# A change to a kernel

A Trainium2 kernel in raw Bass. Each change is traced through the code before it is run; then its result is given, and at the end why.

## The inputs

From the reference program:

~~~python
D_MODEL = 1024
BATCH = 1
SEQ = 256
DEPTH = 2
CONV_WIDTH = D_MODEL // 2
CONV_HEAD_DIM = 64
N_CONV_HEADS = CONV_WIDTH // CONV_HEAD_DIM
CONV_K = 3
SSM_WIDTH = D_MODEL - CONV_WIDTH
SSM_GROUP = 16
SSM_GROUPS = SSM_WIDTH // SSM_GROUP
SSM_STATE = 64
MIX_WIDTH = CONV_WIDTH + SSM_WIDTH
IN_COLS = 3 * CONV_WIDTH + SSM_WIDTH
D_FF = ((8 * D_MODEL // 3 + 127) // 128) * 128
PLE_DIM = 256
EPS = 1e-6
DT_MIN = 1e-3
DT_MAX = 1e-1
kernel_name = "hymba_style_conv_s5_macaron_trunk"
~~~

The reference program's inputs, by name, type and shape:

~~~text
x: float32 [1, 256, 1024]
p: float32 [2, 1, 256, 256]
ffn1_norm: float32 [2, 1024]
ffn1_w_gate: float32 [2, 1024, 2816]
ffn1_w_up: float32 [2, 1024, 2816]
ffn1_w_down: float32 [2, 2816, 1024]
mix_norm: float32 [2, 1024]
w_in: float32 [2, 1024, 2048]
conv_w: float32 [2, 3, 512]
conv_b: float32 [2, 512]
ssm_A_re: float32 [2, 32, 64]
ssm_A_im: float32 [2, 32, 64]
ssm_B_re: float32 [2, 32, 64, 16]
ssm_B_im: float32 [2, 32, 64, 16]
ssm_C_re: float32 [2, 32, 16, 64]
ssm_C_im: float32 [2, 32, 16, 64]
ssm_D: float32 [2, 32, 16]
ssm_log_dt: float32 [2, 32]
glu_w: float32 [2, 512, 512]
glu_b: float32 [2, 512]
conv_out_norm: float32 [2, 512]
ssm_out_norm: float32 [2, 512]
w_out: float32 [2, 1024, 1024]
ffn2_norm: float32 [2, 1024]
ffn2_w_gate: float32 [2, 1024, 2816]
ffn2_w_up: float32 [2, 1024, 2816]
ffn2_w_down: float32 [2, 2816, 1024]
ple_norm: float32 [2, 1024]
ple_w_gate: float32 [2, 1024, 1024]
ple_w_proj: float32 [2, 256, 1024]
final_norm: float32 [1024]
~~~

## The kernel

This version passes the check below. Parts that the changes do not touch are left out, as marked.

~~~python
import math
from contextlib import ExitStack
import concourse.bass as bass
from concourse import mybir
F32 = mybir.dt.float32
F32R = mybir.dt.float32r
I32 = mybir.dt.int32
ALU = mybir.AluOpType
ACT = mybir.ActivationFunctionType
P = 128
D = 1024
SEQ = 256
DEPTH = 2
NT = SEQ // P
KD = D // P
CW = D // 2
NCH = CW // P
FF = 2816
FC = 256
NFC = FF // FC
# ... lines 21 to 23 left out
SLOTS = 3
# ... lines 25 to 42 left out
V_CW, V_CB, V_GB, V_GA, V_GS = 32, 44, 48, 52, 56
# ... lines 44 to 67 left out
def trunk(nc, x, p, ffn1_norm, ffn1_w_gate, ffn1_w_up, ffn1_w_down, mix_norm, w_in, conv_w, conv_b,
# ... lines 69 to 71 left out
    with ExitStack() as ctx:
        def sb(name, shape, dt=F32):
            return ctx.enter_context(nc.sbuf_tensor(name, shape, dt))
        def sem(name):
            return ctx.enter_context(nc.semaphore(name))
        ps = ctx.enter_context(nc.psum_tensor("ps", [P, 8, 512], F32))
# ... lines 78 to 80 left out
        xres = sb("xres", [P, NT, D])
        uH = sb("uH", [P, KD, SEQ], F32R)
        uL = sb("uL", [P, KD, SEQ], F32R)
# ... lines 84 to 90 left out
        pvT = sb("pvT", [P, DEPTH, P])
# ... lines 92 to 94 left out
        ident = sb("ident", [P, P])
        ones = sb("ones", [P, P])
# ... lines 97 to 99 left out
        rs = sb("rs", [P, NT])
# ... lines 101 to 107 left out
        sil = bufB[:, 0:512].rearrange("p (t c) -> p t c", t=NT)
# ... lines 109 to 123 left out
        pvec0 = ctmp[:, 0:P]
# ... lines 125 to 157 left out
        yq = lambda h: yg(h).rearrange("p g (k q c) -> p g q k c", k=T, q=4)
        by_group = lambda a: a.rearrange("p (g x) -> p g x", g=2)
        zgq = zgT.rearrange("p (h e) (c k) -> p h k e c", h=2, k=T)
# ... lines 161 to 167 stand in the diff
        vec0_ld, vec_ld, bc_ld, fin_ld, stored = (sem(n) for n in ("vec0_ld", "vec_ld", "bc_ld", "fin_ld", "stored"))
        consts = sem("consts")
        pv_full, pvt_ps, pvt_done = sem("pv_full"), sem("pvt_ps"), sem("pvt_done")
        pvt0_ps, pvt0_done = sem("pvt0_ps"), sem("pvt0_done")
        x_ready = sem("x_ready")
        xt_ps, tg_done, uh_done, ul_done = sem("xt_ps"), sem("tg_done"), sem("uh_done"), sem("ul_done")
        ssq_done, rs_done = sem("ssq_done"), sem("rs_done")
        gu_t0, sil_done, hid_done, down_t0 = sem("gu_t0"), sem("sil_done"), sem("hid_done"), sem("down_t0")
        ht_turned, hh_done, hl_done, acc_t0 = sem("ht_turned"), sem("hh_done"), sem("hl_done"), sem("acc_t0")
        ct_ps, ct_done, pt_ps, pth_done = sem("ct_ps"), sem("ct_done"), sem("pt_ps"), sem("pth_done")
        ptl_done, hgb_done = sem("ptl_done"), sem("hgb_done")
        ssm_ready, et_ps, et_done = sem("ssm_ready"), sem("et_ps"), sem("et_done")
        etd_done, eti_done = sem("etd_done"), sem("eti_done")
        kt_ps, kt_done = sem("kt_ps"), sem("kt_done")
        kc_ps, kc_done, kc_full, taps_done = sem("kc_ps"), sem("kc_done"), sem("kc_full"), sem("taps_done")
        rsx_done, ems_done, z_out, u4a_done, u4d_done = (
            sem("rsx_done"), sem("ems_done"), sem("z_out"), sem("u4a_done"), sem("u4d_done"))
        du_ps, dle_done = sem("du_ps"), sem("dle_done")
        diag_done, rsb_ps, rsb_done, us_done = sem("diag_done"), sem("rsb_ps"), sem("rsb_done"), sem("us_done")
        c_out, cv_done = sem("c_out"), sem("cv_done")
        dl_ps, rot_in, scan_done, rot_out, s_done, y_ps = (
            sem("dl_ps"), sem("rot_in"), sem("scan_done"), sem("rot_out"), sem("s_done"), sem("y_ps"))
        convd_done, sq_done, sqs_done, st_ps, msy_done, rsy_done = (
            sem("convd_done"), sem("sq_done"), sem("sqs_done"), sem("st_ps"), sem("msy_done"),
            sem("rsy_done"))
        yh_done, yl_done, xa_done = sem("yh_done"), sem("yl_done"), sem("xa_done")
        ysq_done, cub_done, tanh_done, zg_done = sem("ysq_done"), sem("cub_done"), sem("tanh_done"), sem("zg_done")
        zt_ps, ze_done, zgh_done, zgl_done, s0_done = (
            sem("zt_ps"), sem("ze_done"), sem("zgh_done"), sem("zgl_done"), sem("s0_done"))
        glu_h0, th2_done, yy_done = sem("glu_h0"), sem("th2_done"), sem("yy_done")
        pp_done, gate_done, gx_done = sem("pp_done"), sem("gate_done"), sem("gx_done")
        pool_link, dve_link, fin_done, passed = sem("pool_link"), sem("dve_link"), sem("fin_done"), sem("passed")
        fin_x, fin_ms, fin_act, last_half = sem("fin_x"), sem("fin_ms"), sem("fin_act"), sem("last_half")
        PER_SLOT = UNITS // SLOTS
        FFN_BASE = (U_FFN1, U_FFN2)
        def rs_at(l, m):
            return l * 3 + (1, None, 2, 3)[m]
        def used(l, n):
            return l * UNITS + n + 1 + SLOTS
        def placed_act(l, h):
            return l * sum(UA) + sum(UA[:h + 1])
        def placed_dve(l, h):
# ... lines 210 to 215 stand in the diff
        def vectors(engine, l, part=slice(None)):
            rows = [(V_NORM[0], ffn1_norm), (V_NORM[1], mix_norm), (V_NORM[2], ffn2_norm), (V_NORM[3], ple_norm),
                    (V_CB, conv_b), (V_GB, glu_b), (V_GA, conv_out_norm), (V_GS, ssm_out_norm)]
            views = [(pvec[row:row + v.shape[1] // P, :], vec(v, l)) for row, v in rows]
            views.append((pvec[V_CW:V_CW + 3 * NCH, :], conv_w[bass.ds(l, 1)].rearrange("o j (k p) -> (o j k) p", p=P)))
            for row, v in ((V_AR, ssm_A_re), (V_AI, ssm_A_im)):
                views.append((pvec[row:row + NB, :], v[bass.ds(l, 1)].rearrange("o (b g) p -> (o b) (g p)", g=2)))
            views.append((ldt[V_LDT:V_LDT + NB, :], ssm_log_dt[bass.ds(l, 1)].rearrange("o (b g) -> (o b) g", g=2)))
            views.append((pvec[V_D:V_D + NB, 96:128], ssm_D[bass.ds(l, 1)].rearrange("o (b g) h -> (o b) (g h)", g=2)))
            for dst, src in views[part]:
                engine.dma_start(dst, src).then_inc(vec_ld, 16)
        def unit0_quarters(engine, g, w):
            dst = raw[:, 0, :].rearrange("p (k g c) -> p k g c", k=4, g=2)[:, :, g, :]
            src = w[0, 0:4 * P, 0:FC].rearrange("(k p) c -> p k c", p=P)
            engine.dma_start(dst[:, 0], src[:, 0]).then_inc(quarter_ld, 16)
            engine.dma_start(dst[:, 1], src[:, 1]).then_inc(first_ld, 16)
            engine.dma_start(dst[:, 2:4], src[:, 2:4]).then_inc(ld[0], 16)
# ... lines 233 to 240 stand in the diff
                sp.sem_inc(passed, 1)
                for dst, src in halves:
                    sp.dma_start(dst, src).then_inc(ld[slot], 16)
# ... lines 244 to 246 left out
            def gate_up(slot, wg, wu, col, part):
                dst = raw[:, slot, :].rearrange("p (k g c) -> p k g c", k=4, g=2)
                return [(dst[:, :, g, :], w[part * 512:(part + 1) * 512, bass.ds(col, FC)].rearrange("(k p) c -> p k c", p=P))
                        for g, w in enumerate((wg, wu))]
            def ffn(l, base, wg, wu, wd, then=None, later=(), middle=None, after=None):
                def chunk(i, parts):
                    for part in parts:
                        slot = (base - 1 + part) % SLOTS
                        unit(l, i * 3 + (base - 1 + part), slot, gate_up(slot, wg, wu, i * FC, part))
                def back(i):
                    slot = (base + 1) % SLOTS
                    unit(l, i * 3 + (base + 1), slot, rows(slot, wd, (i - 1) * FC))
                for part in range(2):
                    slot = (base + part) % SLOTS
                    halves = gate_up(slot, wg, wu, 0, part)
# ... lines 262 to 273 stand in the diff
                    then()
                chunk(1, (1,))
                if middle:
# ... lines 277 to 291 left out
            def at(w, l):
                return w[bass.ds(l, 1)].rearrange("o a b -> (o a) b")
            def couplings_C(l):
                sp.wait_ge(x_ready, l * 16 + 12)
                sp.sem_inc(passed, 1)
                sp.dma_start(pnat[:], p[bass.ds(l, 1), 0].rearrange("o (t p) d -> p (o t) d", p=P)).then_inc(bc_ld, 16)
                for r, c in enumerate((ssm_C_re, ssm_C_im)):
                    for d in range(2):
                        sp.dma_start(cnat[:, r, :, d, :], c[bass.ds(l, 1)].rearrange("o (q g) h p -> (g h) (o q) p", g=8)).then_inc(bc_ld, 16)
            def couplings_B(l):
                for dst, b in ((br, ssm_B_re), (bi, ssm_B_im)):
                    sp.dma_start(dst, b[bass.ds(l, 1)].rearrange("o (b g) p h -> (g p) (o b) h", g=2)).then_inc(b_ld, 16)
            def next_vectors(l):
                sp.wait_ge(pvt_done, l)
# ... lines 306 to 331 left out
            for t in range(NT):
                sp.wait_ge(fin_done, t + 1)
                sp.dma_start(out[0, t * P:(t + 1) * P, 512:1024], pp[:, t, 512:1024]).then_inc(stored, 16)
            sp.wait_ge(stored, 16 * 4)
        @block.scalar
        def _(act):
            nc.scalar.preload_act_table_set("silu_and_others")
            def split(l, n, slot, load, between=None):
# ... lines 340 to 344 left out
                act.wait_ge(wt_used, l * UNITS + n + 1)
                for a in range(2):
# ... lines 347 to 351 left out
                    nc.scalar.activation(wH[:, slot, w], raw[:, slot, w], ACT.Copy).then_inc(wh_done, 1)
            def split_at(l, n, between=None):
                split(l, n, n % SLOTS, n // SLOTS + 1, between)
            def squares(l, m, t):
                act.wait_ge(x_ready, l * 16 + (16 + 4 * m + 2 * t + 2))
                if t == 1:
                    act.wait_ge(ssq_done, l * 8 + (2 * m + 1))
                if m == 0:
                    nc.scalar.activation(vv[:, :, 2:SEQ + 2], xres[:, t, :].rearrange("p (i n) -> p i n", i=NCH), ACT.Square,
                                         accum_out=ssq[:, t:t + 1]).then_inc(ssq_done, 1)
                    return
                nc.scalar.activation(bufB[:, :], xres[:, t, :], ACT.Square,
                                     accum_out=ssq[:, t:t + 1]).then_inc(ssq_done, 1)
            def last_squares(q):
                act.wait_ge(x_ready, DEPTH * 16 + 16 + q + 1)
# ... lines 367 to 375 stand in the diff
            def norm(l, m, first, second):
                split_at(l, first)
                norm_H(l, m, 0)
                norm_H(l, m, 1)
                squares(l, m, 0)
                squares(l, m, 1)
                norm_H(l, m, 2)
                norm_H(l, m, 3)
                split_at(l, second)
            def mixer_norm(l):
# ... lines 386 to 390 left out
                for g in range(2):
                    nc.scalar.activation(kcf.rearrange("p (x g c) -> p g x c", g=2, c=GRP)[:, g],
                                         ps[:, g, 0:256].rearrange("p (x c) -> p x c", c=GRP), ACT.Copy).then_inc(kt_done, 1)
# ... lines 394 to 398 left out
                nc.scalar.activation(kcf, ps[:, 0, :], ACT.Copy).then_inc(kc_done, 1)
                E_turned(l, 0, 2)
                def diagonals():
                    for t in range(NT):
                        act.wait_ge(rsx_done, l * 2 + (t + 1))
                        nc.scalar.activation(diag[:, t, :], ident[:], ACT.Copy, scale=rs[:, t:t + 1]).then_inc(diag_done, 1)
                split_at(l, U_IN + 2, diagonals)
                act.wait_ge(rsb_ps, l + 1)
                nc.scalar.activation(rsb[:], ps[:, 4, 0:SEQ], ACT.Copy).then_inc(rsb_done, 1)
                if l not in EI_EARLY:
                    E_turned(l, 1, 0)
            def E_turned(l, r, b):
                if r == 0 and b == 0:
                    act.wait_ge(ssm_ready, l * 2 + 2)
                act.wait_ge(et_ps, l * 8 + (4 * r + b + 1))
# ... lines 414 to 429 stand in the diff
                    act.wait_ge(wt_used, used(l, i * 3 + (FFN_BASE[f] + 1)))
                nc.scalar.activation(hTH[:], hTf[:], ACT.Copy).then_inc(hh_done, 1)
            def last_hidden_H(l, f):
                act.wait_ge(ht_turned, l * (2 * NFC) + (f + 1) * NFC)
                for t in range(NT):
                    if t == 0:
                        act.wait_ge(down_t0, l * 2 + (f + 1))
                    else:
                        act.wait_ge(wt_used, used(l, FFN_BASE[f] + 3 * NFC - 2))
                        act.wait_ge(hl_done, l * (2 * NFC + 2) + (f + 1) * (NFC + 1) - 1)
                    nc.scalar.activation(hTH[:, :, t * P:(t + 1) * P],
                                         ps[:, 6, :].rearrange("p (k n) -> p k n", k=2)[:, :, t * P:(t + 1) * P],
                                         ACT.Copy).then_inc(hh_done, 1)
            def vectors_turned(l, first):
                act.wait_ge(pvt_ps, l + 1)
                nc.scalar.activation(pvT[:, l, first:P], ps[:, 7, first:P], ACT.Copy).then_inc(pvt_done, 1)
            def c_turned(l, r):
                act.wait_ge(ct_ps, l * 2 + (r + 1))
                for g in range(2):
                    src = ps[64 * g:64 * g + 64, TURNED[r], :].rearrange("p (b g h) -> p b g h", b=NB, g=2)
                    nc.scalar.activation((cr, nci)[r][64 * g:64 * g + 64], src[:, :, g, :], ACT.Copy,
                                         scale=(1.0, -1.0)[r]).then_inc(ct_done, 1)
            def p_turned(l):
                act.wait_ge(pt_ps, l + 1)
                nc.scalar.activation(pTH[:], ps[:, TURNED[2], :].rearrange("p (k n) -> p k n", k=2),
                                     ACT.Copy).then_inc(pth_done, 1)
# ... lines 456 to 464 stand in the diff
                    if not split_first:
                        hidden_H(l, f, i - 1)
                    for part in range(3):
                        if part == 2:
                            silus(l, f, i, i * 3 + base)
                        u = base + 1 + part
# ... lines 471 to 481 left out
            def split_y(l, k, gain):
                src = (cy, zgT)[k]
                if k == 0:
                    act.wait_ge(wt_used, used(l, U_IN + 7))
                for i in range(NCH):
# ... lines 487 to 490 left out
                    nc.scalar.activation(uH[:, y_at(k, i), :], src[:, i, :], ACT.Copy,
                                         scale=pvT[:, l, gain + i:gain + i + 1]).then_inc(yh_done, 1)
# ... lines 493 to 495 left out
            def mixer(l):
# ... lines 497 to 512 left out
                def conv_first(i):
                    act.wait_ge(z_out, l * 4 + (i // 2 + 1))
                    nc.scalar.activation(cy[:, i, :], vv[:, i, 2:SEQ + 2], ACT.Identity,
                                         scale=pvT[:, l, V_CW + NCH * 2 + i:V_CW + NCH * 2 + i + 1],
# ... lines 517 to 520 left out
                def gelu_tanh(h):
                    at = slice(512 * h, 512 * h + 512)
# ... lines 523 to 582 left out
            def embedding(l):
# ... lines 584 to 590 left out
                def gate(q):
# ... lines 592 to 595 left out
                    elif q >= 2:
                        act.wait_ge(wt_used, used(l, U_GATE + 3))
                    if q >= 2:
                        act.wait_ge(gx_done, l * 4 + (q - 1))
                    nc.scalar.activation(bufB[:, (q % 2) * 512:(q % 2) * 512 + 512], ps[:, 2 + q, :], ACT.Tanh,
                                         scale=rs[:, q // 2:q // 2 + 1]).then_inc(gate_done, 1)
# ... lines 602 to 605 left out
                if l + 1 < DEPTH:
# ... lines 607 to 613 left out
                    split_at(l + 1, 2, lambda: norm_H(l + 1, 0, 2))
                    squares(l + 1, 0, 1)
                    norm_H(l + 1, 0, 3)
                else:
# ... lines 618 to 620 left out
                    gate(3)
                    last_squares(2)
                    finish(0)
# ... lines 624 to 650 stand in the diff
                act.wait_ge(rs_done, 3 * DEPTH + (t + 1))
                act.wait_ge(fin_x, t + 1)
                nc.scalar.activation(pp[:, t, 0:512], pp[:, t, 0:512], ACT.Copy, scale=rs[:, t:t + 1]).then_inc(fin_act, 1)
# ... lines 654 to 656 left out
            for l in range(DEPTH):
# ... lines 658 to 660 left out
                norm(l, 2, U_FFN2 + 1, U_FFN2 + 2)
                ffn(l, 1)
                norm(l, 3, U_GATE, U_GATE + 1)
# ... lines 664 to 671 stand in the diff
                ins.then_inc(dve_link, 1)
                dve.wait_ge(dve_link, links[0])
            def half_split(l, n, slot, a):
                w = slice(a * UNIT // 2, (a + 1) * UNIT // 2)
                dve.wait_ge(wh_done, l * (2 * UNITS) + n * 2 + (a + 3))
                nc.vector.tensor_tensor(wL[:, slot, w], raw[:, slot, w], wH[:, slot, w].bitcast(F32),
                                        ALU.subtract).then_inc((wl_half, wl_done)[a], 1)
            def split(l, n, slot):
                half_split(l, n, slot, 0)
# ... lines 681 to 698 stand in the diff
            def half_norm(l, m, t):
                for step in (gained, rest):
                    for h in range(2):
                        step(l, m, 2 * t + h)
            def residual(l, t, banks, scale, ready, count, say):
                dve.wait_ge(ready, count)
                for h in range(2):
                    s = scale if isinstance(scale, float) else scale[:, t:t + 1]
                    at = xres[:, t, 512 * h:512 * h + 512]
                    nc.vector.scalar_tensor_tensor(at, ps[:, banks[2 * t + h], :], s, at, ALU.mult, ALU.add).then_inc(say, 1)
# ... lines 709 to 734 left out
            def hidden(l, f, i, between=None):
                for t in range(NT):
                    if t == 1 and between:
                        between()
                    dve.wait_ge(sil_done, l * (4 * NFC) + i * 2 + (f * 2 * NFC + t + 1))
                    nc.vector.scalar_tensor_tensor(hid[:, t, :], ps[:, t, FC:2 * FC], rs[:, t:t + 1], sil[:, t, :],
                                                   ALU.mult, ALU.mult).then_inc(hid_done, 1)
            def hidden_L(l, f, i):
                dve.wait_ge(hh_done, l * (2 * NFC + 2) + i + (f * (NFC + 1) + 1))
                nc.vector.tensor_tensor(hTL[:], hTf[:], hTH[:].bitcast(F32), ALU.subtract).then_inc(hl_done, 1)
# ... lines 745 to 750 left out
            def turn_blocks(l, f, i):
                dve.wait_ge(hid_done, l * (4 * NFC) + i * 2 + (f * 2 * NFC + 2))
# ... lines 753 to 757 left out
            def ffn(l, f):
                base = FFN_BASE[f]
                def between():
                    if f == 0:
# ... lines 762 to 770 stand in the diff
                def params_L():
                    dve.wait_ge(pth_done, l + 1)
                    nc.vector.tensor_tensor(pTL[:], ps[:, TURNED[2], :].rearrange("p (k n) -> p k n", k=2),
                                            pTH[:].bitcast(F32), ALU.subtract).then_inc(ptl_done, 1)
                def step(i, turned=True, params=False, split_first=False):
                    if split_first:
                        half_split(l, i * 3 + base + 1, (base + 1) % SLOTS, 0)
                    hidden_L(l, f, i - 1)
                    for part in range(3):
                        u = base + 1 + part
# ... lines 781 to 801 left out
                for t in range(NT):
                    dve.wait_ge(hh_done, l * (2 * NFC + 2) + (f * (NFC + 1) + NFC + t))
# ... lines 804 to 889 left out
            def mixer(l):
                def cubic(h):
                    at = t1[:, 512 * h:512 * h + 512]
                    dve.wait_ge(ysq_done, l * 2 + (h + 1))
                    nc.vector.scalar_tensor_tensor(by_group(at), by_group(at), 1.0, yg(h), ALU.add, ALU.mult).then_inc(cub_done, 1)
                def gelu(h):
                    at = t1[:, 512 * h:512 * h + 512]
# ... lines 897 to 902 left out
                def gelu_L(h):
                    dve.wait_ge(zgh_done, l * 2 + (h + 1))
                    at = (slice(None), slice(NCH + 2, NCH + 4))
                    high, low = (hTH[:], hTL[:]) if h == 0 else (uH[at], uL[at])
# ... lines 907 to 949 left out
                for h in range(2):
                    dve.wait_ge(th2_done, l * 4 + (2 * h + 2))
                    at = zgT[:, 2 * h:2 * h + 2, :]
# ... lines 953 to 965 left out
            def embedding(l):
                split_at(l, U_GATE + 2)
                split_at(l, U_GATE + 3)
                def gated(q):
                    at = bufB[:, (q % 2) * 512:(q % 2) * 512 + 512]
# ... lines 971 to 1008 left out
            def weighted(t):
# ... lines 1010 to 1012 left out
                nc.vector.tensor_tensor(pp[:, t, 0:512], xres[:, t, 0:512], regT[:, 0:512], ALU.mult).then_inc(fin_x, 1)
# ... lines 1014 to 1019 left out
            def finish(t):
                dve.wait_ge(rs_done, 3 * DEPTH + (t + 1))
# ... lines 1022 to 1044 stand in the diff
                into_mixer(l)
                mixer(l)
                into_norm(l, 2, SIDE_BANKS, rs_y[:, 1, :], 3, U_WOUT_S + 1, U_FFN2 + 1, U_FFN2 + 2)
                ffn(l, 1)
                into_norm(l, 3, ACC, 0.5, 4, U_PROJ - 1, U_GATE, U_GATE + 1)
                embedding(l)
            assert links[0] == DEPTH * DVE_LINKS, links
# ... lines 1052 to 1058 stand in the diff
            g.affine_select(out=ident[:], in_=ident[:], compare_op=ALU.not_equal, fill=1.0, base=0,
                            pattern=[[-1, P]], channel_multiplier=1).then_inc(consts, 1)
            g.memset(mhalf[:], -0.5).then_inc(consts, 1)
            g.memset(mone[:], -1.0).then_inc(consts, 1)
# ... lines 1063 to 1070 stand in the diff
                pool.wait_ge(ssq_done, l * 8 + (2 * m + 2))
                pool.sem_inc(passed, 1)
                link(g.tensor_scalar(ms[:], ssq[:], four / D, four * EPS, ALU.mult, ALU.add))
                g.tensor_tensor(rs[:], ms[:], mhalf[:, 0:NT], ALU.pow).then_inc(rs_done, 1)
# ... lines 1075 to 1219 left out
            def mixer(l):
                for t in range(NT):
                    pool.wait_ge(ssq_done, l * 8 + (t + 3))
                    link(g.tensor_scalar(ms[:, t:t + 1], ssq[:, t:t + 1], 1.0 / D, EPS, ALU.mult, ALU.add))
                    g.tensor_tensor(rs[:, t:t + 1], ms[:, t:t + 1], mhalf[:, 0:1], ALU.pow).then_inc(rsx_done, 1)
# ... lines 1225 to 1233 left out
                for k in range(2):
                    pool.wait_ge(sq_done, l * 2 + (k + 1))
                    link(g.tensor_tensor(sqy[:, 0:2, :], sqy[:, 0:2, :], sqy[:, 2:4, :], ALU.add))
                    g.tensor_tensor(sqy[:, 0, :], sqy[:, 0, :], sqy[:, 1, :], ALU.add).then_inc(sqs_done, 1)
                    pool.wait_ge(msy_done, l * 2 + (k + 1))
# ... lines 1239 to 1246 stand in the diff
            spread_steps(0)
            pool.wait_ge(pv_full, 1)
            for l in range(DEPTH):
# ... lines 1250 to 1268 left out
            g.tensor_tensor(rs[:, 0:1], ms[:, 0:1], mhalf[:, 0:1], ALU.pow).then_inc(rs_done, 1)
            pool.wait_ge(fin_ms, 2)
            g.tensor_tensor(rs[:, 1:2], ms[:, 1:2], mhalf[:, 0:1], ALU.pow).then_inc(rs_done, 1)
        @block.tensor
# ... lines 1273 to 1279 stand in the diff
                return mul(o, sL, vH, start=False, stop=stop)
            def take(l, n):
                pe.wait_ge(wl_done, l * UNITS + n + (1 + SLOTS))
# ... lines 1283 to 1289 stand in the diff
                    last = nc.tensor.transpose(ps[:, 2 + q, k * P:(k + 1) * P],
                                               xres[:, t, (4 * h + k) * P:(4 * h + k + 1) * P], ident[:])
                last.then_inc(xt_ps, 1)
            def gate_up_tile(slot, part, t, beside={}):
                for k in range(4):
                    if k in beside:
                        beside[k]()
                    at = (slice(None), 4 * part + k, slice(t * P, (t + 1) * P))
                    w = slice(512 * k, 512 * k + 512)
                    last = mm3(ps[:, t, :], uH[at], uL[at], wH[:, slot, w], wL[:, slot, w],
                               part == 0 and k == 0, part == 1 and k == 3)
                if t == 1:
                    last.then_inc(wt_used, 1)
                elif part == 1:
                    last.then_inc(gu_t0, 1)
# ... lines 1305 to 1308 left out
            def turn_vectors(l):
                pe.wait_ge(pv_full, l + 1)
                nc.tensor.transpose(ps[:, 7, 0:P], pvec[:], ident[:]).then_inc(pvt_ps, 1)
            def first_gate_up(l, f):
                base = FFN_BASE[f]
                last_quarter = {1: lambda: turn_x(l, 0, 3)} if f == 0 else {}
                for t in range(NT):
                    for part in range(2):
                        pe.wait_ge(ul_done, l * 16 + (8 * f + 2 * t + part + 1))
                        if t == 0:
                            pe.wait_ge(wl_half, l * UNITS + (base + part + 1))
                        gate_up_tile((base + part) % SLOTS, part, t,
                                     {2: lambda n=base + part: take(l, n)} if t == 0 else last_quarter if part == 0 else {})
                        if t == 0 and part == 0:
                            turn_x(l, 2 * f, 2)
# ... lines 1324 to 1348 stand in the diff
                    for h in range(2):
                        w = slice(D * k + 512 * h, D * k + 512 * h + 512)
                        last = mm3(ps[:, banks[2 * t + h], :], sH[at], sL[at], wH[:, slot, w], wL[:, slot, w],
# ... lines 1352 to 1356 left out
            def rows2(l, n, sH, sL, k0, banks, first, end, slot=None, say_t0=None, beside=(), between=None):
# ... lines 1358 to 1364 left out
                rows_tile(slot, sH, sL, k0, banks, 1, first, end, beside).then_inc(wt_used, 1)
# ... lines 1366 to 1368 left out
            def down(l, f, i, n, slot, first=False, **more):
                pe.wait_ge(hl_done, l * (2 * NFC + 2) + i + (f * (NFC + 1) + 1))
                rows2(l, n, hTH, hTL, 0, ACC, first, False, slot=slot, **more)
            def last_down(l, f):
                done = l * (2 * NFC + 2) + (f + 1) * (NFC + 1)
                pe.wait_ge(hl_done, done - 1)
                rows2(l, FFN_BASE[f] + 3 * NFC - 1, hTH, hTL, 0, ACC, False, True, say_t0=acc_t0,
                      beside=[turn_tile0(l, (1, 3)[f])], between=lambda: pe.wait_ge(hl_done, done))
            def turn_hidden(l, f, i):
                pe.wait_ge(hid_done, l * (4 * NFC) + i * 2 + (f * 2 * NFC + 2))
# ... lines 1379 to 1385 left out
            def step(l, f, i):
                base = FFN_BASE[f]
# ... lines 1388 to 1406 left out
            def turn_params(l, which):
                if which < 2:
                    if which == 0:
                        pe.wait_ge(pvt_done, l + 1)
                        pe.wait_ge(bc_ld, (l + 1) * (16 * NBC))
                        pe.wait_ge(tg_done, l * 16 + 4)
# ... lines 1413 to 1416 left out
                else:
                    for k in range(2):
                        for t in range(NT):
                            last = nc.tensor.transpose(ps[:, TURNED[which], k * SEQ + t * P:k * SEQ + (t + 1) * P],
                                                       pnat[:, t, k * P:(k + 1) * P], ident[:])
                    last.then_inc(pt_ps, 1)
            def ffn(l, f):
                base = FFN_BASE[f]
                if l + f == 0:
# ... lines 1426 to 1435 stand in the diff
                take(l, base + 3)
                gate_up_tile((base + 3) % SLOTS, 1, 0)
                if f == 0:
                    for which in range(3):
                        turn_params(l, which)
                gate_up_tile((base + 3) % SLOTS, 1, 1)
                if f == 0:
                    pe.wait_ge(ct_done, l * 4 + 4)
                down(l, f, 0, base + 4, (base + 4) % SLOTS, first=True)
# ... lines 1445 to 1454 left out
            def w_in_unit(l, j, beside={}):
# ... lines 1456 to 1466 left out
                if j == 0:
                    pe.wait_ge(ul_done, l * 16 + 8)
# ... lines 1469 to 1502 left out
            def mixer(l):
# ... lines 1504 to 1518 left out
                def turn_drive(h):
                    for n in range(2):
                        pe.wait_ge(dle_done, l * 4 + (2 * h + n + 1))
                        for p in range(4):
                            at = 512 * n + P * p
# ... lines 1524 to 1578 left out
                for h in range(2):
                    pe.wait_ge(zgl_done, l * 2 + (h + 1))
                    for i in range(NCH):
                        if h == 0 and i >= 2:
                            pe.wait_ge(z_out, l * 4 + (i + 1))
                        for k in range(2 * h, 2 * h + 2):
                            c = slice(i * P, (i + 1) * P)
                            high, low = (hTH[:, k, :], hTL[:, k, :]) if h == 0 else (uH[:, NCH + k, :], uL[:, NCH + k, :])
# ... lines 1587 to 1604 left out
            def embedding(l):
                if l + 1 < DEPTH:
                    pe.wait_ge(pvt_done, l + 2)
                rows2(l, U_PROJ, pTH, pTL, 0, SIDE_BANKS, True, True,
                      between=lambda: (turn_x(l, 3, 2), turn_x(l, 3, 3)))
                pe.wait_ge(ul_done, l * 16 + 14)
                rows2(l, U_GATE, uH, uL, 0, ACC, True, False, between=lambda: pe.wait_ge(ul_done, l * 16 + 16))
# ... lines 1612 to 1614 left out
                if l + 1 == DEPTH:
# ... lines 1616 to 1619 left out
                    for h in range(2):
                        for j in (2, 3):
                            for k in range(2):
                                at = (slice(None), 2 * j + k, slice(P, 2 * P))
# ... lines 1624 to 1628 left out
                    last.then_inc(wt_used, 2)
                    return
                for t in range(NT):
                    for j in (2, 3):
                        n = U_GATE + j
                        if t == 0:
                            take(l, n)
                        last = rows_tile(n % SLOTS, uH, uL, 2 * j, ACC, t, False, j == 3, [turned] if j == 3 else ())
                        if t == 1:
                            last.then_inc(wt_used, 1)
                        elif j == 3:
# ... lines 1640 to 1652 stand in the diff
                ffn(l, 1)
                embedding(l)
_INS = ["x", "p", "ffn1_norm", "ffn1_w_gate", "ffn1_w_up", "ffn1_w_down", "mix_norm", "w_in", "conv_w", "conv_b",
# ... lines 1656 to 1673 left out
~~~

## The check

Each version is built for the chip and then run in the instruction-level simulator with its race detector on. The run must end, and the outputs must be finite and agree with the reference within bounds. A version can fail by a data race, a semaphore race, a deadlock, NaN or inf, wrong values, a read of memory that it has not written, or a refusal by the build. The simulator fills memory that was never written with NaN and refuses most reads of bytes that still belong to an earlier tile.

## Change 1, to the kernel above

~~~diff
--- before.py
+++ after.py
@@ -161,7 +161,8 @@
         thv = th.rearrange("p (i n) -> p i n", i=NCH)
         ld = [sem(f"ld{s}") for s in range(SLOTS)]
         first_ld, second_ld, b_ld = sem("first_ld"), sem("second_ld"), sem("b_ld")
-        quarter_ld, x_half_ld = sem("quarter_ld"), sem("x_half_ld")
+        quarter_ld, x_half_ld, x1_half_ld = sem("quarter_ld"), sem("x_half_ld"), sem("x1_half_ld")
+        ones_done, first_xt, first_uh, first_ul = sem("ones_done"), sem("first_xt"), sem("first_uh"), sem("first_ul")
         wl_quarter = sem("wl_quarter")
         wh_done, wl_half, wl_done, wt_used = sem("wh_done"), sem("wl_half"), sem("wl_done"), sem("wt_used")
         x_ld = [sem(f"x_ld{t}") for t in range(NT)]
@@ -210,6 +211,8 @@
             return 32 * l + 16 * (h + 1) - placed_act(l, h)
         def y_at(k, i):
             return NCH * k + i
+        def first_turned(t, k):
+            return ps[:, 2 + k, 0:P] if t == 0 else ps[:, 6 + k // 2, (k % 2) * P:(k % 2 + 1) * P]
         block = ctx.enter_context(nc.Block())
         def vec(w, l):
             return w[bass.ds(l, 1)].rearrange("o (k p) -> (o k) p", p=P)
@@ -233,8 +236,6 @@
         @block.sync
         def _(sp):
             sp.dma_start(xres[:, 0, 0:512], x[0, 0:P, 0:512]).then_inc(x_half_ld, 16)
-            sp.wait_ge(consts, 1)
-            sp.dma_start(pvec0[0:KD, :], vec(ffn1_norm, 0)).then_inc(vec0_ld, 16)
             unit0_quarters(sp, 0, ffn1_w_gate)
             def unit(l, n, slot, halves):
                 sp.wait_ge(wl_done, l * UNITS + n + 1)
@@ -262,12 +263,14 @@
                     if l == 0 and base + part == 0:
                         halves = []
                     if l == 0 and base + part == 1:
-                        sp.dma_start(xres[:, 1, :], x[0, P:2 * P, :]).then_inc(x_ld[1], 16)
+                        sp.dma_start(xres[:, 1, 0:512], x[0, P:2 * P, 0:512]).then_inc(x1_half_ld, 16)
                         for dst, src in halves:
                             sp.dma_start(dst[:, 0:2], src[:, 0:2]).then_inc(second_ld, 16)
                         halves = [(dst[:, 2:4], src[:, 2:4]) for dst, src in halves]
                     unit(l, base + part, slot, halves)
                 if l == 0 and base == U_FFN1:
+                    sp.wait_ge(consts, 1)
+                    vectors(sp, 0, slice(2, 13))
                     sp.wait_ge(second_ld, 32)
                 chunk(1, (0,))
                 if then:
@@ -367,9 +370,9 @@
                 squared = (vv[:, 0:2, 2:SEQ + 2], vv[:, 2:4, 2:SEQ + 2], hTf[:], tg[:, 0, :].rearrange("p (i n) -> p i n", i=2))[q]
                 nc.scalar.activation(squared, xres[:, q // 2, (q % 2) * 512:(q % 2) * 512 + 512].rearrange("p (i n) -> p i n", i=2),
                                      ACT.Square, scale=1.0 / 32, accum_out=ssqf[:, q:q + 1]).then_inc(ssq_done, 1)
-            def norm_H(l, m, q):
+            def norm_H(l, m, q, nth=None):
                 t, h, turn = q // 2, q % 2, q
-                act.wait_ge(tg_done, l * 16 + (4 * m + turn + 1))
+                act.wait_ge(tg_done, l * 16 + (4 * m + (nth or turn + 1)))
                 nc.scalar.activation(uH[:, 4 * h:4 * h + 4, t * P:(t + 1) * P],
                                      tg[:, turn % 2, :].rearrange("p (k n) -> p k n", k=4),
                                      ACT.Copy).then_inc(uh_done, 1)
@@ -414,16 +417,18 @@
                 nc.scalar.activation((ETr, ETi)[r][:, 4 * b:4 * b + 4, :],
                                      ps[:, E_BANKS[r][b], :].rearrange("p (b c) -> p b c", b=4),
                                      ACT.Copy).then_inc(et_done, 1)
+            def silu(l, f, i, unit_b, t):
+                if t == 0:
+                    act.wait_ge(gu_t0, l * (2 * NFC) + i + (f * NFC + 1))
+                else:
+                    act.wait_ge(wt_used, used(l, unit_b))
+                nc.scalar.activation(sil[:, t, :], ps[:, t, 0:FC], ACT.Silu,
+                                     scale=rs[:, t:t + 1]).then_inc(sil_done, 1)
             def silus(l, f, i, unit_b, between=None):
-                for t in range(NT):
-                    if t == 1 and between:
-                        between()
-                    if t == 0:
-                        act.wait_ge(gu_t0, l * (2 * NFC) + i + (f * NFC + 1))
-                    else:
-                        act.wait_ge(wt_used, used(l, unit_b))
-                    nc.scalar.activation(sil[:, t, :], ps[:, t, 0:FC], ACT.Silu,
-                                         scale=rs[:, t:t + 1]).then_inc(sil_done, 1)
+                silu(l, f, i, unit_b, 0)
+                if between:
+                    between()
+                silu(l, f, i, unit_b, 1)
             def hidden_H(l, f, i):
                 act.wait_ge(ht_turned, l * (2 * NFC) + i + (f * NFC + 1))
                 if not (isinstance(i, int) and i == 0):
@@ -456,9 +461,14 @@
             def ffn(l, f):
                 base = FFN_BASE[f]
                 if l + f == 0:
-                    split_at(0, 2)
-                act.wait_ge(rs_done, rs_at(l, 2 * f))
-                silus(l, f, 0, base + 1, lambda: split_at(l, base + 3))
+                    def first_silu():
+                        act.wait_ge(rs_done, 1)
+                        silu(0, 0, 0, 1, 0)
+                    split_at(0, 2, first_silu)
+                    split_at(0, 3, lambda: silu(0, 0, 0, 1, 1))
+                else:
+                    act.wait_ge(rs_done, rs_at(l, 2 * f))
+                    silus(l, f, 0, base + 1, lambda: split_at(l, base + 3))
                 if f == 1 and l + 1 < DEPTH:
                     vectors_turned(l + 1, 0)
                 def step(i, split_first=False):
@@ -624,27 +634,34 @@
                     last_squares(3)
                     finish(1)
             def first_norm():
+                act.dma_start(pvec0[0:KD, :], vec(ffn1_norm, 0)).then_inc(vec0_ld, 16)
+                unit0_quarters(act, 1, ffn1_w_up)
                 act.dma_start(xres[:, 0, 512:1024], x[0, 0:P, 512:1024]).then_inc(x_ld[0], 16)
-                unit0_quarters(act, 1, ffn1_w_up)
+                act.dma_start(xres[:, 1, 512:1024], x[0, P:2 * P, 512:1024]).then_inc(x_ld[1], 16)
                 act.wait_ge(consts, 1)
-                vectors(act, 0, slice(0, 4))
+                vectors(act, 0, slice(0, 2))
+                act.sem_inc(uh_done, 2)
+                def high(t, k):
+                    act.wait_ge(first_xt, 4 * t + k + 1)
+                    nc.scalar.activation(uH[:, k, t * P:(t + 1) * P], first_turned(t, k), ACT.Copy,
+                                         scale=pvT[:, 0, k:k + 1]).then_inc(first_uh, 1)
                 act.wait_ge(pvt0_ps, 1)
                 nc.scalar.activation(pvT[:, 0, 0:KD], ps[:, 7, 0:KD], ACT.Copy).then_inc(pvt0_done, 1)
-                vectors(act, 0, slice(4, 7))
+                act.wait_ge(pvt0_done, 1)
                 act.wait_ge(wt_used, 1)
                 for k in range(4):
+                    high(0, k)
                     if k < 3:
                         act.wait_ge((quarter_ld, first_ld, ld[0])[k], 32)
                     w = slice(512 * k, 512 * k + 512)
                     nc.scalar.activation(wH[:, 0, w], raw[:, 0, w], ACT.Copy).then_inc(wh_done, 1)
-                    if k == 0:
-                        norm_H(0, 0, 0)
-                norm_H(0, 0, 1)
-                vectors(act, 0, slice(7, 13))
-                squares(0, 0, 0)
-                norm_H(0, 0, 2)
+                for k in range(4):
+                    high(1, k)
+                def tile0():
+                    squares(0, 0, 0)
+                    norm_H(0, 0, 1, 3)
+                split_at(0, 1, tile0)
                 norm_H(0, 0, 3)
-                split_at(0, 1)
                 squares(0, 0, 1)
                 vectors_turned(0, KD)
             def finish(t):
@@ -664,8 +681,11 @@
                 embedding(l)
         @block.vector
         def _(dve):
+            nc.vector.memset(ones[:], 1.0).then_inc(ones_done, 1)
             dve.sem_inc(wl_done, SLOTS)
             dve.sem_inc(ptl_done, 1)
+            dve.sem_inc(tg_done, 2)
+            dve.sem_inc(ul_done, 2)
             links = [0]
             def link(l, ins):
                 links[0] += 1
@@ -681,18 +701,18 @@
                 half_split(l, n, slot, 1)
             def split_at(l, n):
                 split(l, n, n % SLOTS)
-            def gained(l, m, q):
+            def gained(l, m, q, nth=None):
                 h, turn = q % 2, q
-                dve.wait_ge(xt_ps, l * 16 + (4 * m + q + 1))
+                dve.wait_ge(xt_ps, l * 16 + (4 * m + (nth or q + 1)))
                 if turn >= 2:
                     dve.wait_ge(ul_done, l * 16 + (4 * m + turn - 1))
                 g = pvT[:, l, V_NORM[m] + 4 * h:V_NORM[m] + 4 * h + 4].unsqueeze(2).to_broadcast([P, 4, P])
                 nc.vector.tensor_tensor(tg[:, turn % 2, :].rearrange("p (k n) -> p k n", k=4),
                                         ps[:, 2 + q, :].rearrange("p (k n) -> p k n", k=4), g,
                                         ALU.mult).then_inc(tg_done, 1)
-            def rest(l, m, q):
+            def rest(l, m, q, nth=None):
                 t, h, turn = q // 2, q % 2, q
-                dve.wait_ge(uh_done, l * 16 + (4 * m + turn + 1))
+                dve.wait_ge(uh_done, l * 16 + (4 * m + (nth or turn + 1)))
                 at = (slice(None), slice(4 * h, 4 * h + 4), slice(t * P, (t + 1) * P))
                 nc.vector.tensor_tensor(uL[at], tg[:, turn % 2, :].rearrange("p (k n) -> p k n", k=4),
                                         uH[at].bitcast(F32), ALU.subtract).then_inc(ul_done, 1)
@@ -762,9 +782,9 @@
                         split_at(l, base + 2)
                     split_at(l, base + 3)
                 if l + f == 0:
-                    split_at(0, 2)
-                    hidden(0, 0, 0, lambda: half_split(0, 3, 0, 0))
-                    half_split(0, 3, 0, 1)
+                    half_split(0, 2, 2, 0)
+                    hidden(0, 0, 0, lambda: half_split(0, 2, 2, 1))
+                    split_at(0, 3)
                 else:
                     hidden(l, f, 0, between)
                 turn_blocks(l, f, 0)
@@ -1022,23 +1042,26 @@
                 nc.vector.scalar_tensor_tensor(pp[:, t, 512:1024], xres[:, t, 512:1024], rs[:, t:t + 1], regT[:, 512:1024],
                                                ALU.mult, ALU.mult).then_inc(fin_done, 1)
             def first_norm():
+                def low(t, k):
+                    dve.wait_ge(first_uh, (k + 1, 5 + k | 1)[t])
+                    at = (slice(None), k, slice(t * P, (t + 1) * P))
+                    nc.vector.scalar_tensor_tensor(uL[at], first_turned(t, k), pvT[:, 0, k:k + 1], uH[at].bitcast(F32),
+                                                   ALU.mult, ALU.subtract).then_inc(first_ul, 1)
                 dve.wait_ge(pvt0_done, 1)
-                gained(0, 0, 0)
                 for k in range(4):
+                    low(0, k)
                     w = slice(512 * k, 512 * k + 512)
                     dve.wait_ge(wh_done, k + 1)
                     nc.vector.tensor_tensor(wL[:, 0, w], raw[:, 0, w], wH[:, 0, w].bitcast(F32),
                                             ALU.subtract).then_inc((wl_quarter, wl_half, wl_quarter, wl_done)[k], 1)
-                    if k == 0:
-                        rest(0, 0, 0)
-                gained(0, 0, 1)
-                rest(0, 0, 1)
-                gained(0, 0, 2)
+                for k in range(4):
+                    low(1, k)
+                half_split(0, 1, 1, 0)
+                gained(0, 0, 1, 3)
+                rest(0, 0, 1, 3)
                 gained(0, 0, 3)
-                rest(0, 0, 2)
+                half_split(0, 1, 1, 1)
                 rest(0, 0, 3)
-                half_split(0, 1, 1, 0)
-                half_split(0, 1, 1, 1)
             first_norm()
             for l in range(DEPTH):
                 ffn(l, 0)
@@ -1052,7 +1075,6 @@
         @block.gpsimd
         def _(pool):
             g = nc.gpsimd
-            g.memset(pvec0, 0.0)
             g.memset(pvec[:], 0.0).then_inc(consts, 1)
             g.memset(ident[:], 0.0).then_inc(consts, 1)
             pool.wait_ge(consts, 2)
@@ -1063,8 +1085,7 @@
             for t in range(NCH):
                 last = g.memset(vv[:, t, 0:2], 0.0)
             last.then_inc(consts, 1)
-            g.memset(ones[:], 1.0).then_inc(consts, 1)
-            pool.wait_ge(consts, 7)
+            pool.wait_ge(consts, 6)
             links = [0]
             def inv_rms(l, m):
                 four = 4.0 if m == 3 else 1.0
@@ -1239,8 +1260,7 @@
                     g.tensor_tensor(rs_y[:, k, :], ms_y[:, k, :], mhalf[:, 0:NT], ALU.pow).then_inc(rsy_done, 1)
             clear_tables(regE)
             for t in range(NT):
-                if t == 0:
-                    pool.wait_ge(x_half_ld, 16)
+                pool.wait_ge((x_half_ld, x1_half_ld)[t], 16)
                 pool.wait_ge(x_ld[t], 16)
                 pool.sem_inc(x_ready, (18, 2)[t])
             clear_tables(Gr, Gi)
@@ -1273,7 +1293,7 @@
         def _(pe):
             mul = nc.tensor.matmul
             pe.sem_inc(wt_used, SLOTS)
-            pe.wait_ge(consts, 3)
+            pe.sem_inc(xt_ps, 2)
             def mm3(o, sH, sL, vH, vL, start, stop):
                 mul(o, sH, vH, start=start, stop=False)
                 mul(o, sH, vL, start=False, stop=False)
@@ -1283,7 +1303,7 @@
             def turn_x(l, m, q):
                 t, h = q // 2, q % 2
                 if l + m == 0:
-                    pe.wait_ge(x_half_ld if q == 0 else x_ld[t], 16)
+                    pe.wait_ge(x_ld[t], 16)
                 else:
                     pe.wait_ge(x_ready, l * 16 + (16 + 4 * m + q + 1))
                 for k in range(4):
@@ -1324,25 +1344,26 @@
                             if f == 1:
                                 turn_x(l, 2 * f, 3)
             def very_first_gate_up():
-                def second_quarter():
-                    pe.wait_ge(wl_half, 1)
-                def third_quarter():
-                    pe.wait_ge(wl_quarter, 2)
-                    turn_x(0, 0, 2)
-                    turn_x(0, 0, 3)
-                unit0 = {1: second_quarter, 2: third_quarter, 3: lambda: take(0, 0)}
-                unit1 = {2: lambda: take(0, 1)}
-                for part in range(2):
-                    for t in range(NT):
-                        pe.wait_ge(ul_done, 2 * t + part + 1)
-                        if t == 0 and part == 0:
-                            pe.wait_ge(wl_quarter, 1)
-                        elif t == 0:
-                            pe.wait_ge(wl_half, 2)
-                        gate_up_tile(part, part, t, (unit0, unit1)[part] if t == 0 else {})
-                    if part == 0:
-                        pe.wait_ge(pvt0_done, 1)
-                        turn_vectors(0)
+                def tile0(k):
+                    if k == 2:
+                        first_turn(1)
+                    pe.wait_ge(first_ul, k + 1)
+                    if k < 3:
+                        pe.wait_ge((wl_quarter, wl_half, wl_quarter)[k], (1, 1, 2)[k])
+                    else:
+                        take(0, 0)
+                def tile1(k):
+                    pe.wait_ge(first_ul, 4 + k + 1)
+                    if k in (1, 3):
+                        turn_x(0, 0, k)
+                gate_up_tile(0, 0, 0, {k: lambda k=k: tile0(k) for k in range(4)})
+                gate_up_tile(0, 0, 1, {k: lambda k=k: tile1(k) for k in range(4)})
+                turn_vectors(0)
+                pe.wait_ge(ul_done, 3)
+                pe.wait_ge(wl_half, 2)
+                gate_up_tile(1, 1, 0, {2: lambda: take(0, 1)})
+                pe.wait_ge(ul_done, 4)
+                gate_up_tile(1, 1, 1)
             def rows_tile(slot, sH, sL, k0, banks, t, first, end, beside=()):
                 for k in range(2):
                     at = (slice(None), k0 + k, slice(t * P, (t + 1) * P))
@@ -1426,10 +1447,13 @@
                     very_first_gate_up()
                 else:
                     first_gate_up(l, f)
-                take(l, base + 2)
+                if l + f == 0:
+                    pe.wait_ge(wl_half, 3)
+                else:
+                    take(l, base + 2)
                 for t in range(NT):
                     pe.wait_ge(hid_done, l * (4 * NFC) + (f * 2 * NFC + t + 1))
-                    gate_up_tile((base + 2) % SLOTS, 0, t)
+                    gate_up_tile((base + 2) % SLOTS, 0, t, {2: lambda: take(0, 2)} if l + f + t == 0 else {})
                     if f == 1 and t == 1 and l + 1 < DEPTH:
                         turn_vectors(l + 1)
                 hidden_read(l, f, 0)
@@ -1640,13 +1664,19 @@
                             last.then_inc(acc_t0, 1)
             def warm(count):
                 for _ in range(count):
-                    mul(ps[:, 6, 0:P], ident[:], ident[:], start=True, stop=True)
+                    mul(ps[:, 6, 0:P], ones[:], ones[:], start=True, stop=True)
+            def first_turn(t):
+                pe.wait_ge((x_half_ld, x1_half_ld)[t], 16)
+                for k in range(4):
+                    nc.tensor.transpose(first_turned(t, k), xres[:, t, k * P:(k + 1) * P], ident[:]).then_inc(first_xt, 1)
+            pe.wait_ge(ones_done, 1)
             warm(5)
+            pe.wait_ge(consts, 3)
             pe.wait_ge(vec0_ld, 16)
-            nc.tensor.transpose(ps[:, 7, 0:P], pvec0, ident[:]).then_inc(pvt0_ps, 1)
-            turn_x(0, 0, 0)
-            turn_x(0, 0, 1)
-            warm(6)
+            nc.tensor.transpose(ps[:, 7, 0:KD], pvec0[0:KD, :], ident[0:KD, 0:KD]).then_inc(pvt0_ps, 1)
+            warm(2)
+            first_turn(0)
+            warm(4)
             for l in range(DEPTH):
                 ffn(l, 0)
                 mixer(l)
~~~

### Trace

1. Inventory, in the diff's order.
- Semaphores added: `x1_half_ld`, `ones_done`, `first_xt`, `first_uh`, `first_ul`.
- `first_turned(t, k)`: tile 0 is in banks 2..5, columns 0:128. Tile 1 is in bank 6 (k=0,1) and bank 7 (k=2,3).
- SP: the `pvec0` load leaves. `xres[:, 1, 0:512]` signals `x1_half_ld`, and vectors 2:13 move here.
- ACT: `norm_H` takes `nth`, `silus` is split into `silu`, and the first `ffn` nests its silus inside the splits. `first_norm` is rewritten around `high`.
- DVE: `ones` memset, seeds of 2 on `tg_done` and `ul_done`, `nth` in `gained` and `rest`, reordered half splits, `first_norm` rewritten around `low`.
- Pool: the `pvec0` and `ones` memsets leave, `consts` becomes 6, and there are two half-load waits.
- PE: seed of 2 on `xt_ps`, `turn_x` wait, `very_first_gate_up`, a half take for unit 2, `warm` on `ones`, `first_turn`.

2. Is `consts` still complete? Pool increments for pvec, ident, affine_select, mhalf, mone and vv: six, matching `pool.wait_ge(consts, 6)`. PE's wait for 3 comes before the first use of `ident`; the affine_select follows Pool's own wait for 2, so 3 covers it. `ones` is written by DVE and covered by `ones_done`.

3. Does dropping the `pvec0` memset expose unwritten bytes? The load writes `pvec0[0:KD, :]`, 8 rows. The transpose reads `pvec0[0:KD, :]` with `ident[0:KD, 0:KD]` and writes `ps[:, 7, 0:KD]`. ACT copies exactly those 8 columns to `pvT[:, 0, 0:KD]`. No missing row is read.

4. Vector loads: the views number 8 + 1 + 2 + 1 + 1 = 13. ACT issues 0:2 and SP issues 2:13, so `vec_ld` gets the same total. Both issuers wait for `consts` 1 first, after the pvec memset.

5. Opening order up to tile 0.
- PE runs `first_turn(0)`: four transposes, `first_xt` = 1..4.
- ACT `high(0, k)` waits `first_xt` k+1, reads bank 2+k, raises `first_uh` to k+1.
- DVE `low(0, k)` evaluates `(k + 1, 5 + k | 1)[0]` = 1, 2, 3, 4 and raises `first_ul` to k+1.
Each tile 0 block has its own bank, so PE writing bank 3 beside ACT reading bank 2 does not collide. DVE reads bank 2+k only after ACT did.

6. Tile 1's transposes. At k=2 of `tile0`, PE runs `first_turn(1)`, having already passed `first_ul` 2, so `pvt0_done` is reached and the old read of bank 7 is over. Bank 6 was written by `warm` on the same queue. `first_xt` rises 5, 6, 7, 8.
Can PE write a bank that ACT reads? `high(1, 0)` waits `first_xt` 4·1+0+1 = 5 and reads bank 6, while the transpose giving 6 also writes bank 6, all partitions. Nothing orders the two. The Trainium skill's PSUM page says different engines on one bank × quadrant collide even at disjoint columns. ACT reaches this point after four weight quarters, so overlap in time depends on load arrival. A possible fault remains open here.

7. What does DVE wait for in tile 1? The line is `dve.wait_ge(first_uh, (k + 1, 5 + k | 1)[t])`. In Python `+` binds tighter than `|`, so the value is `(5 + k) | 1`:
- k=0: 5 | 1 = 5
- k=1: 6 | 1 = 7
- k=2: 7 | 1 = 7
- k=3: 8 | 1 = 9
The reading `5 + (k | 1)` would give 6, 6, 8, 8, matching two blocks per bank, but it is not what is written.

8. Can `first_uh` reach 9? Its only increment is in `high`: `.then_inc(first_uh, 1)`. `high` is called for k 0..3 with t=0 and k 0..3 with t=1, eight times. The semaphore is new in this diff, has no seed (`act.sem_inc(uh_done, 2)` is another one), and lines left out are unchanged, so they cannot name it. The maximum is 8, and `low(1, 3)` waits for 9 for ever.

9. Who follows? `first_ul` stops at 7. PE in `tile1(3)` waits `first_ul` 4+3+1 = 8 and stops inside `gate_up_tile(0, 0, 1, ...)`. `turn_x(0, 0, 3)` and the `wt_used` increment of unit 0 do not happen. DVE never reaches `half_split(0, 1, 1, 0)`, so `wl_half` stays at 1. ACT then blocks in `norm_H(0, 0, 1, 3)`, waiting `tg_done` 3 with only the seed of 2. SP and Pool run out of progress behind `wl_done` and later counts. No engine can free DVE.

10. The smaller value at k=0 has a second effect. With 5, DVE `low(1, 0)` may read bank 6 while ACT's `high(1, 1)` reads bank 6 too; the PSUM page counts reads against reads as a collision. DVE first has its last weight quarter of 512 elements to subtract after `wh_done` 4, while ACT runs its short copies, so this overlap also depends on timing. At k=1 and k=2 the wait is 7: k=1 is safe, but k=2 can meet `high(1, 3)` in bank 7.

11. Remaining places. Seeds: `xt_ps` 2 + turns 1 and 3 = 4; `tg_done`, `uh_done` and `ul_done` likewise 4, so the per-layer bases hold. `gained(0, 0, 3)` reuses `tg[:, 1]`, and its `ul_done` wait of 2 is met by the seed alone. ACT's read is covered because `rest(0, 0, 1, 3)` waited `uh_done` 3; the preceding DVE read is guarded by queue order only. PE's `turn_x(0, 0, 1)` rewrites bank 3 after `first_ul` 6, past both tile 0 readers. It waits `x_ld[t]` only, which is the load of the half it reads, `xres[:, t, 512:1024]`.
Unit 2: `wl_half` 3 and then `take(0, 2)` at k=2 match DVE's two halves, and DVE's `half_split(0, 2, 2, 1)` depends only on ACT's copy. ACT's silu for tile 0 sits between the halves and waits on `gu_t0`, which needs only unit 1. No cycle appears there.

12. Weighing. The wait for 9 against eight increments fails on every schedule, before the first gate/up tile finishes. The bank 6 and 7 overlaps in steps 6 and 10 lie slightly earlier in the program but need particular timing, or a detector that judges banks by ordering alone; they are the main alternative. The forecast is a deadlock at DVE's `low(1, 3)`.

Verdict before the run: it deadlocks (chance of passing: 3 in 100).

### Result

The version failed with a data race.

~~~text
PsumBankConflict: PSUM bank conflict (core 0): Activation READ(ps) and the earlier PE WRITE(ps) both use PSUM bank 6, partitions 0-31, and nothing orders them: the earlier instruction is PE instruction #24 and engine Activation is only synchronized with PE instructions through #23.
Prior Instruction I-4237 :  PE Matmult out=[dt.float32@ps_set+3200:[[4096, 128], [1, 128]]] in=[dt.float32@ident_set:[[128, 128], [1, 128]], dt.float32@xres_set+1152:[[2048, 128], [1, 128]]] start_tensor_calc=True stop_tensor_calc=True is_transpose=True tile_size=(128, 128) tile_position=(0, 0)  update:S[first_xt]++1
Current Instruction I-600 : ACT Activation wait:S[first_xt]>=5 out=[dt.float32r@uH_set+128:[[2048, 128], [1, 128]]] in=[dt.float32@ps_set+3072:[[4096, 128], [1, 128]], 0, dt.float32@pvT_set:[[256, 128], [1, 1]], 0] func=ActivationFunctionType.Copy  update:S[first_uh]++1
~~~

## Trying a fix

Step 6 of the trace found it: ACT I-600 waits `first_xt` 5 to read bank 6, while PE I-4237, instruction #24, transposes the next block into the same bank. Steps 7, 8 and 10 give the same bank pairing slip in DVE's wait, and step 11 the stale `ul_done` count.

~~~diff
--- before.py
+++ after.py
@@ -643,5 +643,5 @@
                 act.sem_inc(uh_done, 2)
                 def high(t, k):
-                    act.wait_ge(first_xt, 4 * t + k + 1)
+                    act.wait_ge(first_xt, (k + 1, 5 + (k | 1))[t])
                     nc.scalar.activation(uH[:, k, t * P:(t + 1) * P], first_turned(t, k), ACT.Copy,
                                          scale=pvT[:, 0, k:k + 1]).then_inc(first_uh, 1)
@@ -1044,5 +1044,5 @@
             def first_norm():
                 def low(t, k):
-                    dve.wait_ge(first_uh, (k + 1, 5 + k | 1)[t])
+                    dve.wait_ge(first_uh, (k + 1, 5 + (k | 1))[t])
                     at = (slice(None), k, slice(t * P, (t + 1) * P))
                     nc.vector.scalar_tensor_tensor(uL[at], first_turned(t, k), pvT[:, 0, k:k + 1], uH[at].bitcast(F32),
@@ -1060,4 +1060,5 @@
                 gained(0, 0, 1, 3)
                 rest(0, 0, 1, 3)
+                dve.wait_ge(ul_done, 3)
                 gained(0, 0, 3)
                 half_split(0, 1, 1, 1)
~~~

For tile 1 both waits become 6, 6, 8, 8, so ACT starts after both transposes of a bank and DVE after both ACT reads; neither semaphore is asked for more than its eight increments. PE issues the four transposes together, so no cycle arises. The `ul_done` wait of 3 is met by `rest(0, 0, 1, 3)` just before it. The remaining risk is a fault later in the rewritten opening that the first one hid. Chance of passing: 83 in 100.

The patched version passed the check.

The passing run confirms the three edits together, not on a chip. The waits of 6, 6, 8, 8 cure the race and the wait for 9; they give up ACT's and DVE's starts after a bank's first block, not the change's aim. The added `dve.wait_ge(ul_done, 3)` was not tested alone: no message called for it, and it orders the reuse of `tg[:, 1]`, which the stale wait for 2 in `gained` left to queue order.

## Why change 1 failed

The rule is the Trainium skill's PSUM page's: accesses of two engines to one bank and quadrant need an order, even at disjoint columns. Before the change, `last.then_inc(xt_ps, 1)` signalled once, after all four blocks of a bank.

On a chip the fault does harm only when the accesses overlap: the page reports `PSUM_COLLISION` and mostly wrong data for a colliding reader. Whether they overlap here depends on timing and was not run.

The trace in hindsight. Step 6 found the exact pair, then left it open because "overlap in time depends on load arrival". Step 12 ranked it below the wait for 9 as needing "particular timing, or a detector that judges banks by ordering alone". The check runs a race detector, and a missing order is there on every schedule. `high(1, 0)` also comes before `low(1, 3)`, which needs `first_uh` increments that follow it. Both facts were in the printed text, so the race should have come first. Step 12 also puts the hang too early: `gate_up_tile(0, 0, 0)` needs `first_ul` only up to 4 and finishes, and PE would stop in `gate_up_tile(0, 0, 1)`, as step 9 says.

Steps 7 and 8 hold on recount: 5, 7, 7, 9 against eight increments is a second, certain hang. No run showed it, since the race stopped the first one and the patched version mends both waits at once. That same line removes step 10's overlaps.

Step 6 named only bank 6; `high(1, 2)`, waiting for 7, had the same gap in bank 7.

To carry over. When transposes that signal one by one share a PSUM bank, check each reader on another engine against every write into that bank and quadrant, not only against the write of its own block: either the reader waits for that write, or the write waits for the reader. Two engines' accesses to one bank and quadrant with no order between them count as a failure under the race detector, whatever the likely timing.
